# A change to a kernel

A Trainium2 kernel in raw Bass. Each change is traced through the code before it is run; then its result is given, and at the end why.

## The inputs

From the reference program:

~~~python
D_MODEL = 1024
BATCH = 1
SEQ = 256
DEPTH = 2
GRID_W = 64
CTX_LEN = 256
N_MIXERS = 2
N_HEADS = 16
HEAD_DIM = D_MODEL // N_HEADS
NA_KH = 8
NA_KW = 16
NA_QCB = NA_KW
NA_KCB = 2 * NA_KW
WA_KV_HEADS = 4
WA_GROUPS = N_HEADS // WA_KV_HEADS
WA_WINDOW = 128
WA_BLOCK = 128
D_FF = 2816
FFN_RES = 0.5
ROPE_BASE = 10000.0
N_MOD = 9
ALPHA = (2 * DEPTH) ** 0.25
BETA = (8 * DEPTH) ** -0.25
LN_EPS = 1e-5
NEG_INF = -1e30
N_NA_LAYERS = (DEPTH + 1) // 2
N_WA_LAYERS = DEPTH // 2
EPS = 1e-6
FFN_DIM = 1408
Q_BLOCK = 128
SB_HEADS = 4
SB_HEAD_DIM = 64
SB_WIDTH = SB_HEADS * SB_HEAD_DIM
ML_HEADS = 4
ML_HEAD_DIM = 128
ML_WIDTH = ML_HEADS * ML_HEAD_DIM
ML_CHUNK = 128
ML_CONV = 4
ML_FORGET_BIAS_LO = 3.0
ML_FORGET_BIAS_HI = 6.0
MLA_HEADS = 4
MLA_NOPE = 64
MLA_ROPE = 32
MLA_QK = MLA_NOPE + MLA_ROPE
MLA_V = 64
MLA_WIDTH = MLA_HEADS * MLA_V
MLA_Q_RANK = 256
MLA_KV_RANK = 128
ROPE_THETA = 10000.0
N_BRANCH = 3
N_IN = sum(w for _, w in SEGMENTS)
_drawn_inputs = setup_inputs
def setup_inputs(seed=0):
    out = dict(first_inputs(seed))
    for name, value in second_inputs(seed + 1).items():
        if name != "x":
            out[name + "_2"] = value
    return out
def setup_inputs(seed=0):
    import zlib
    import numpy as np
    out = dict(_drawn_inputs(seed))
    spreads = {}
    factors = {'b_mod': 4.81,
     'na_rpb': 8.0,
     'wa_sinks': 8.0,
     'ffn1_norm_2': 4.368,
     'mix_norm_2': 3.165,
     'ml_conv_b_2': 50.69,
     'ml_out_norm_2': 7.252,
     'mla_q_norm_2': 8.0,
     'mla_kv_norm_2': 8.0,
     'mla_q_gain_2': 8.0,
     'mla_k_gain_2': 8.0,
     'ffn2_norm_2': 5.486}
    for name, (base, spread) in spreads.items():
        noise = np.random.default_rng([zlib.crc32(name.encode()), seed]).standard_normal(out[name].shape)
        drawn = base * np.exp(spread * noise) if base else spread * noise
        out[name] = __import__('jax').numpy.asarray(drawn.astype(out[name].dtype))
    for name, factor in factors.items():
        out[name] = (out[name] * factor).astype(out[name].dtype)
    return out
~~~

## The kernel

This version passes the check below. Parts that the changes do not touch are left out, as marked.

~~~python
from contextlib import ExitStack
import numpy as np
import concourse.bass as bass
from concourse import mybir
P = 128
D = 1024
KC = D // P
S = 256
T2 = 2 * S
FF = 2816
HALF = FF // 2
FC = HALF // P
FF2 = 1408
NH = 16
HD = 64
# ... lines 16 to 26 left out
QK = 96
# ... lines 28 to 34 left out
AX = mybir.AxisListType
# ... lines 36 to 38 left out
    def up(self, label=None):
        self.n += 1
        if label is not None:
            self.book[(self.name, label)] = self.n
        return self.sem, 1
    def here(self):
        return self.sem, self.n
    def at(self, *label):
        label = label[0] if len(label) == 1 else label
        if (self.name, label) not in self.book:
            self.book.setdefault("missing", set()).add((self.name, label))
        return self.sem, self.book.get((self.name, label), 1)
def columns(*widths):
    at, out = 0, {}
# ... lines 53 to 73 left out
        at, n = cols[name]
# ... lines 75 to 130 left out
        for half in range(halves):
# ... lines 132 to 156 left out
def build(nc, A, book):
# ... lines 158 to 161 left out
    def sb(name, shape, dt=F32, scope=ctx, ahead=0):
        if ahead:
            scope.enter_context(nc.sbuf_tensor("ahead_of_" + name, [P, ahead // 4], F32))
        return scope.enter_context(nc.sbuf_tensor(name, shape, dt))
# ... lines 166 to 169 left out
    banks = ctx.enter_context(nc.psum_tensor("banks", [P, 8, 512], F32))
# ... lines 171 to 213 left out
    u2 = sb("u2", [P, KC, 2, S], F32R, scope=block2, ahead=384)
    u2hi, u2lo = u2[:, :, 0], u2[:, :, 1]
# ... lines 216 to 222 left out
    gate = sb("gate", [P, 6, S], scope=block2)
# ... lines 224 to 262 left out
        at, n = cols[name]
        return table[:, at:at + n]
    def vec2(l, name, k=0, n=1):
        at = VEC2[name][0] + k
# ... lines 267 to 271 left out
    product = sem("product_done")
    evicted = sem("product_evicted")
# ... lines 274 to 290 left out
    PE_, ACT_, DVE_, POOL_ = tally("pe_step"), tally("act_step"), tally("dve_step"), tally("pool_step")
# ... lines 292 to 302 left out
    after_norm = [ph for name, ph in phases.items() if name.endswith((".in0", ".q", ".z"))]
    split_early = {ph.u0 + 1 for ph in after_norm}
    def split_hi(act, u, it=None, early=False):
        if u >= n_units or (it is None and u in split_early and not early):
            return
        act.wait_ge(landed[u % 2], plus(16 * (u // 2 + 1), 16, it))
        if u >= 2:
            act.wait_ge(product, plus(2 * (u - 1), 4, it))
        act.copy(whi[u % 2][:, 0:unit_size[u]], raw[u % 2][:, 0:unit_size[u]]).then_inc(hi_done, 1)
    def split_lo(dve, u, it=None, early=False):
        if u >= n_units or (it is None and u in split_early and not early):
            return
        n = unit_size[u]
        dve.wait_ge(hi_done, plus(u + 1, 2, it))
        dve.tensor_tensor(wlo[u % 2][:, 0:n], raw[u % 2][:, 0:n], whi[u % 2][:, 0:n].bitcast(F32),
                          ALU.subtract).then_inc(lo_done, 1)
    def split_piece(u, piece):
        n = unit_size[u] // 2
        return slice(piece * n, (piece + 1) * n)
    def split_hi_piece(act, u, piece):
        a = split_piece(u, piece)
        if piece == 0:
            act.wait_ge(landed[u % 2], 16 * (u // 2 + 1))
            act.wait_ge(product, 2 * (u - 1))
        ins = act.copy(whi[u % 2][:, a], raw[u % 2][:, a])
        if piece:
            ins.then_inc(hi_done, 1)
        else:
            ins.then_inc(*ACT_.up(("first half hi", u)))
    def split_lo_piece(dve, u, piece):
        a = split_piece(u, piece)
        if piece:
            dve.wait_ge(hi_done, u + 1)
        else:
            dve.wait_ge(*ACT_.at("first half hi", u))
        ins = dve.tensor_tensor(wlo[u % 2][:, a], raw[u % 2][:, a], whi[u % 2][:, a].bitcast(F32), ALU.subtract)
        if piece:
            ins.then_inc(lo_done, 1)
        else:
            ins.then_inc(*DVE_.up(("first half lo", u)))
    def split_lo_half(dve, u, piece):
        a = split_piece(u, piece)
        dve.wait_ge(hi_done, u + 1)
        ins = dve.tensor_tensor(wlo[u % 2][:, a], raw[u % 2][:, a], whi[u % 2][:, a].bitcast(F32), ALU.subtract)
        if piece:
            ins.then_inc(lo_done, 1)
        else:
            ins.then_inc(*DVE_.up(("first half lo", u)))
    def sweep(e, ph, one, tail=0):
        first = min(2, ph.n)
        for i in range(first):
            one(ph.u0 + i, i, None)
        pairs = (ph.n - first - 1 - tail) // 2 if ph.n >= 8 else 0
        if pairs:
            with e.Fori(0, pairs) as it:
                for j in range(2):
                    one(ph.u0 + first + j, 2 * it + (first + j), it)
        for i in range(first + 2 * pairs, ph.n):
            one(ph.u0 + i, i, None)
    def start_unit(pe, u, it=None, per=2):
        pe.wait_ge(lo_done, plus(u + 1, per, it))
        if u >= 2:
            pe.wait_ge(evicted, plus(u - 1, per, it))
    def bank(u, half):
        return 2 * (u % 2) + half
    def cols(t, u, k, a, b):
        return t[u % 2][:, k * 256 + a:k * 256 + b]
    def in_blocks(ap):
        if ap.shape[-1] % 16:
            return ap
        return ap.rearrange("p (m l c) -> p l m c", l=4, c=4)
    def feature_major(pe, u, half, chunks, x_hi, x_lo, T, out=None, arrived=None):
        out = banks[:, bank(u, half), 0:T] if out is None else out
        out = in_blocks(out)
        for n, k in enumerate(chunks):
            if arrived is not None:
                pe.wait_ge(*arrived(k))
            w_hi, w_lo = cols(whi, u, k, half * P, half * P + P), cols(wlo, u, k, half * P, half * P + P)
            x, low = in_blocks(x_hi[:, k, 0:T]), in_blocks(x_lo[:, k, 0:T])
            pe.matmul(out, w_hi, x, start=(n == 0), stop=False)
# ... lines 383 to 388 stand in the diff
            if arrived is not None:
                pe.wait_ge(*arrived(k))
            w_hi, w_lo = cols(whi, u, k, half * P, half * P + P), cols(wlo, u, k, half * P, half * P + P)
            x = both(k)
            if n < len(chunks) - 1:
                pe.matmul(whole, w_hi, in_blocks(x), start=(n == 0), stop=False)
                pe.matmul(high, w_lo, in_blocks(x[:, 0:S]), start=False, stop=False)
            else:
                pe.matmul(high, w_lo, in_blocks(x[:, 0:S]), start=False, stop=False)
                mm = pe.matmul(whole, w_hi, in_blocks(x), start=False, stop=True)
        return mm
    def chunk_product(pe, u, half, k, x_hi, x_lo, T):
        out = in_blocks(banks[:, bank(u, half), 0:T])
        w_hi, w_lo = cols(whi, u, k, half * P, half * P + P), cols(wlo, u, k, half * P, half * P + P)
        x, low = in_blocks(x_hi[:, k, 0:T]), in_blocks(x_lo[:, k, 0:T])
        pe.matmul(out, w_hi, x, start=(k == 0), stop=False)
        pe.matmul(out, w_hi, low, start=False, stop=False)
        return pe.matmul(out, w_lo, x, start=False, stop=(k == KC - 1))
    PARTS = ((0, S), (S, T2))
    def part_product(pe, u, half, k, x_hi, x_lo, part, start, stop):
        a, b = PARTS[part]
        out = in_blocks(banks[:, bank(u, half), a:b])
        w_hi, w_lo = cols(whi, u, k, half * P, half * P + P), cols(wlo, u, k, half * P, half * P + P)
        x, low = in_blocks(x_hi[:, k, a:b]), in_blocks(x_lo[:, k, a:b])
        pe.matmul(out, w_hi, x, start=start, stop=False)
        pe.matmul(out, w_hi, low, start=False, stop=False)
        return pe.matmul(out, w_lo, x, start=False, stop=stop)
    def part_unit(pe, u, half, chunks, x_hi, x_lo, part):
        for k in range(chunks):
            mm = part_product(pe, u, half, k, x_hi, x_lo, part, k == 0, k == chunks - 1)
        return mm
    def out_in_parts_pe(pe, ph, chunks, x_hi, x_lo, s):
        u2, u3 = ph.u0 + 2, ph.u0 + 3
        for u in (u2, u3):
            start_unit(pe, u)
            for half in range(2):
                part_unit(pe, u, half, chunks, x_hi, x_lo, 0).then_inc(latent_product, 1)
        for cc in range(4, KC):
            pe.wait_ge(*DVE_.at("h part", s, cc, 0))
            part_unit(pe, u2 + (cc - 4) // 2, cc % 2, chunks, x_hi, x_lo, 1).then_inc(product, 1)
            if cc == 4:
                part_means_pe(pe, s, 0)
    def part_means_pe(pe, s, part):
        a, b = PARTS[part]
        for bank_, summed, last, ready, name in (
                (4 + 2 * part, sums[:, 0, a:b], h[:, KC - 1, a:b], h_ready(s, KC - 1, part), "mean"),
                (5 + 2 * part, sums[:, 1, a:b], squares[:, (KC - 1) % 2, a:b], ACT_.at("sq", s, KC - 1, part), "means")):
            pe.wait_ge(*POOL_.at("sum" if name == "mean" else "sq sum", s, KC - 2, part))
            pe.matmul(banks[:, bank_, a:b], c("mean1024"), summed, start=True, stop=False)
            pe.wait_ge(*ready)
            pe.matmul(banks[:, bank_, a:b], c("mean1024"), last, start=False, stop=True)\
                .then_inc(*PE_.up((name, s, part)))
    def first_latents_pe(pe, u, s):
        pe.wait_ge(*DVE_.at("first half lo", u))
        pe.wait_ge(evicted, u - 1)
        for k in range(KC):
            if k == KC // 2:
                pe.wait_ge(lo_done, u + 1)
            pe.wait_ge(*DVE_.at("u", s, k, 0))
            for half in range(2):
                mm = part_product(pe, u, half, k, uhi, ulo, 0, k == 0, k == KC - 1)
                if s == 4 and k == KC - 1:
                    mm.then_inc(product, 1)
            if k == (6 if s == 2 else 3):
                part_means_pe(pe, s, 1)
    def first_two_units_pe(pe, ph, s):
        u0, u1 = ph.u0, ph.u0 + 1
        first_latents_pe(pe, u0, s)
        start_unit(pe, u1)
        for half in range(2):
            part_unit(pe, u1, half, KC, uhi, ulo, 0)
        for k in range(KC):
            pe.wait_ge(*DVE_.at("u", s, k, 1))
            for half in range(2):
                mm = part_product(pe, u0, half, k, uhi, ulo, 1, k == 0, k == KC - 1)
                if k == KC - 1:
                    mm.then_inc(product, 1)
        for half in range(2):
            part_unit(pe, u1, half, KC, uhi, ulo, 1).then_inc(product, 1)
    UNREAD_PRODUCTS = 24
    WITH_SHIFT = S + 2
    def centred_first_unit(pe, ph, s):
# ... lines 471 to 476 left out
        for k in range(KC):
            pe.wait_ge(*DVE_.at("centred input", s, k))
            for half in range(2):
                mm = chunk_product(pe, u, half, k, uhi, ulo, WITH_SHIFT)
                if k == KC - 1:
                    mm.then_inc(product, 1)
            if k == 1:
                means_pe(pe, s, S)
    def first_unit(pe, ph, s, x_hi, x_lo, T):
        u = ph.u0
        start_unit(pe, u)
        for k in range(KC):
            pe.wait_ge(*DVE_.at("u", s, k))
            for half in range(2):
                mm = chunk_product(pe, u, half, k, x_hi, x_lo, T)
                if k == KC - 1:
                    mm.then_inc(product, 1)
# ... lines 494 to 514 left out
    def mod_load(pool, n, it=None):
# ... lines 516 to 528 left out
    def mod_products(dve, n, it=None, source=None, ready=None):
# ... lines 530 to 582 left out
    def start_units_pe(pe):
        def chunk(u, k):
            for half in range(2):
                mm = chunk_product(pe, u, half, k, uhi, ulo, T2)
                if k == KC - 1:
                    mm.then_inc(product, 1)
# ... lines 589 to 603 left out
        at = VEC1["b_mod"][0] + n
# ... lines 605 to 636 left out
    def vectors_dve(dve, chunks, *parts):
# ... lines 638 to 640 left out
        at = VEC1["b_mod"][0]
# ... lines 642 to 646 left out
        for what, s in zip(parts[0::2], parts[1::2]):
            l, j = s // 3, s % 3
            for v in range(2):
# ... lines 650 to 656 left out
                if what == "gate":
# ... lines 658 to 667 left out
    VECTORS_AFTER = {
        "L0.ffn0.in0": ((2, 3), ("gate", 0)), "L0.ffn0.in1": ((4, 5), ("in", 1, "gate", 1)),
        "L0.k": ((6, 7, 8), ("in", 2, "gate", 2)), "L0.ffn1.in0": ((9, 10), ("in", 3)),
        "L0.ffn1.in1": ((11, 12), ("gate", 3)), "L1.ffn0.in0": ((13, 14), ("in", 4, "gate", 4)),
        "L1.ffn0.in1": ((15, 16, 17), ("in", 5, "gate", 5, "in", 6))}
# ... lines 673 to 807 left out
    def layer_input_act(act, s, T, ready, scale, shift, x_hi, src=None):
        for cc in range(KC):
            if ready is not None:
                act.wait_ge(*ready(cc))
            x = h[:, cc] if src is None else src(cc)
# ... lines 813 to 866 left out
    def last_evicted(ph):
        return lambda cc: (DVE_.at("half of last unit", ph.u0) if cc == KC - 2 else (evicted, ph.u0 + cc // 2 + 1))
    def out_of(s):
        return phases[{1: "L0.ffn0.out1", 2: "L0.wo", 3: "L0.ffn1.out1", 4: "L1.ffn0.out1"}[s]]
    def h_ready(s, cc, part):
        u = out_of(s).u0 + cc // 2
        if cc < 4 or (part == 1 and cc % 2):
            return evicted, u + 1
        return DVE_.at("h part", s, cc, part)
    def add_part_dve(dve, s, cc, part, gated_by, ready):
        a, b = PARTS[part]
        u, half = out_of(s).u0 + cc // 2, cc % 2
        if part:
            dve.wait_ge(product, 2 * u + half + 1)
# ... lines 881 to 883 left out
        ins = dve.scalar_tensor_tensor(h[:, cc, a:b], banks[:, bank(u, half), a:b], gated_by(cc, part),
                                       h[:, cc, a:b], ALU.mult, ALU.add)
        if part and half:
            ins.then_inc(evicted, 1)
        else:
            ins.then_inc(*DVE_.up(("h part", s, cc, part)))
# ... lines 890 to 1024 left out
    def norm_in_parts_act(act, s):
        u0 = out_of(s).u0
        split_hi(act, u0 + 1)
        for i in range(2):
            split_hi(act, u0 + i + 2)
            for cc in (2 * i, 2 * i + 1):
                act.wait_ge(evicted, u0 + i + 1)
# ... lines 1032 to 1063 left out
        before = None if cc <= 4 else part
# ... lines 1065 to 1111 left out
    def folded_hi_act(act, s, cc):
        l, name = FOLDED[s]
        act.activation(u2hi[:, cc, 0:S], h[:, cc, 0:S], ACT.Identity, scale=vec2(l, name, cc))\
            .then_inc(*ACT_.up(("u hi", s, cc)))
    def folded_lo_dve(dve, s, cc):
        l, name = FOLDED[s]
        dve.wait_ge(*ACT_.at("u hi", s, cc))
        dve.scalar_tensor_tensor(u2lo[:, cc, 0:S], h[:, cc, 0:S], vec2(l, name, cc),
                                 u2hi[:, cc, 0:S].bitcast(F32), ALU.mult, ALU.subtract)\
# ... lines 1121 to 1130 left out
    def first_z_units_pe(pe, l, s):
        u0 = phases[f"M{l}.z"].u0
        for u in (u0, u0 + 1):
            start_unit(pe, u)
            for k in range(KC):
                pe.wait_ge(*DVE_.at("first", s, k))
                for half in range(2):
                    mm = chunk_product(pe, u, half, k, yhi, ylo, S)
                    if k == KC - 1:
                        mm.then_inc(product, 1)
# ... lines 1141 to 1144 left out
        for k in range(KC):
            pe.wait_ge(*DVE_.at("u", s, k))
            for tile in range(2):
                ts = slice(tile * P, tile * P + P)
                out = in_blocks(banks[:, bank(u, tile), 0:256])
                w, low = in_blocks(cols(whi, u, k, 0, 256)), in_blocks(cols(wlo, u, k, 0, 256))
                pe.matmul(out, u2hi[:, k, ts], w, start=(k == 0), stop=False)
                pe.matmul(out, u2hi[:, k, ts], low, start=False, stop=False)
                mm = pe.matmul(out, u2lo[:, k, ts], w, start=False, stop=(k == KC - 1))
                if k == KC - 1:
                    mm.then_inc(product, 1)
    def first_z_dve(dve, l, i):
        u, out, name = phases[f"M{l}.z"].u0 + i, (sbq, sbk)[i], ("sbq scaled", "sbk scaled")[i]
        for half in range(2):
            dve.wait_ge(product, 2 * u + half + 1)
            dve.tensor_tensor(out[:, half], banks[:, bank(u, half), 0:S], rstd[:, 0:S], ALU.mult)\
# ... lines 1161 to 1180 left out
    def last_norm1_act(act, s):
        rstd_act(act, s, S, True)
        act.wait_ge(*DVE_.at("vX", s))
        for cc in range(KC):
            act.wait_ge(*DVE_.at("n", s, cc))
            act.activation(u2hi[:, cc, 0:S], h[:, cc, 0:S], ACT.Identity, scale=vX1[:, cc:cc + 1],
# ... lines 1187 to 1207 left out
    def first_z_act(act, l):
        u = phases[f"M{l}.z"].u0
        act.wait_ge(*DVE_.at("sbq bias"))
        for half in range(2):
            act.wait_ge(*DVE_.at("sbq scaled", l, half))
            ins = act.activation(sbq[:, half], sbq[:, half], ACT.Identity, scale=HD ** -0.5, bias=vec2(l, "b_sbq", half))
        ins.then_inc(evicted, 1)
# ... lines 1215 to 1224 left out
    seen, at = {}, 0
# ... lines 1226 to 1234 left out
    folded_seen, at = {}, 0
# ... lines 1236 to 1254 left out
    def folded_in_dve(dve, name, s, buf):
        ph = phases[name]
        def one(u, i, it):
# ... lines 1258 to 1264 left out
            dve.wait_ge(product, plus(2 * u + 1, 4, it))
            if f >= 2:
                dve.wait_ge(f_split, plus(f - 1, 2, it))
            dve.tensor_tensor(buf["a"][:, u % 2, 0:S], banks[:, bank(u, 0), 0:S], rstd[:, 0:S], ALU.mult)                .then_inc(f_scaled, 1)
            dve.wait_ge(product, plus(2 * u + 2, 4, it))
            if name in SHIFTED:
                b = bank(u, 0)
                dve.tensor_copy(small[:, 2 * (u % 2):2 * (u % 2) + 2], banks[:, b:b + 2, S]).then_inc(f_shift, 1)
            dve.tensor_tensor(buf["full"][:, u % 2, 0:S], banks[:, bank(u, 1), 0:S], rstd[:, 0:S], ALU.mult)                .then_inc(evicted, 1)
            if u == ph.u0 and s != 7 and name != "L1.ffn1.in1":
                split_lo(dve, u + 2)
            dve.wait_ge(evicted, plus(u + 1, 2, it))
# ... lines 1277 to 1291 left out
    def ffn_in_pe(pe, name, s, T, x_hi, x_lo):
        ph = phases[name]
        centred = CENTRED_IN.get(name)
        def one(u, i, it):
# ... lines 1296 to 1308 left out
            for half in range(2):
                if name.startswith("L1.ffn1"):
                    feature_major(pe, u, half, range(KC), uhi, ulo, WITH_SHIFT).then_inc(product, 1)
                else:
                    feature_major(pe, u, half, range(KC), x_hi, x_lo, T).then_inc(product, 1)
        sweep(pe, ph, one)
    def ffn_in_act(act, name, T, buf):
        ph = phases[name]
        def one(u, i, it):
# ... lines 1318 to 1320 left out
            act.wait_ge(product, plus(2 * u + 1, 4, it))
            if u >= 2:
                act.wait_ge(evicted, plus(u - 1, 2, it))
            act.activation(buf["a"][:, u % 2, 0:T], banks[:, bank(u, 0), 0:T], ACT.Silu).then_inc(f_silu, 1)
            if T == S and (it is not None or u + 1 < ph.u0 + ph.n):
                split_hi(act, u + 2, it)
            act.wait_ge(evicted, plus(u + 1, 2, it))
            act.copy(buf["hi"][:, i, 0:T], buf["full"][:, u % 2, 0:T]).then_inc(f_hi, 1)
        sweep(act, ph, one, 2 if T == S else 0)
    def ffn_in_dve(dve, name, T, buf):
        ph = phases[name]
        def one(u, i, it):
# ... lines 1333 to 1335 left out
            dve.wait_ge(product, plus(2 * u + 2, 4, it))
# ... lines 1337 to 1339 left out
            dve.tensor_tensor(buf["full"][:, u % 2, 0:T], buf["a"][:, u % 2, 0:T], banks[:, bank(u, 1), 0:T],
                              ALU.mult).then_inc(evicted, 1)
# ... lines 1342 to 1351 left out
    def ffn_out_pe(pe, name, T, buf, s=None):
        ph, before = phases[name], seen[name.replace("out", "in")]
        for i in range(ph.n if s is None else 2):
            start_unit(pe, ph.u0 + i)
            for half in range(2):
                arrived = (lambda k: (f_split, before + k + 1)) if i + half == 0 else None
                if T == S and i < ph.n - 1:
                    mm = paired_tile(pe, ph.u0 + i, half, range(FC), buf["both"], arrived)
                else:
                    mm = feature_major(pe, ph.u0 + i, half, range(FC), buf["hi"], buf["lo"], T, arrived=arrived)
                mm.then_inc(product, 1)
        if s is not None:
            out_in_parts_pe(pe, ph, FC, buf["hi"], buf["lo"], s)
    def out_pe(pe, name, T, x_hi, x_lo, arrived, s=None, both=None):
        ph = phases[name]
        start_unit(pe, ph.u0)
        for k in range(KC):
            pe.wait_ge(*arrived(k))
            for half in range(2):
                mm = chunk_product(pe, ph.u0, half, k, x_hi, x_lo, T)
                if k == KC - 1:
                    mm.then_inc(product, 1)
        for i in range(1, ph.n if s is None else 2):
            start_unit(pe, ph.u0 + i)
            for half in range(2):
                if both is not None and i < ph.n - 1:
                    mm = paired_tile(pe, ph.u0 + i, half, range(KC), both)
                else:
                    mm = feature_major(pe, ph.u0 + i, half, range(KC), x_hi, x_lo, T)
                mm.then_inc(product, 1)
        if s is not None:
            out_in_parts_pe(pe, ph, KC, x_hi, x_lo, s)
    def out_act(act, name, s=None, T=None):
# ... lines 1385 to 1387 left out
        for i in range(ph.n):
# ... lines 1389 to 1392 left out
            if s in FOLDED or s in FIRST_FOLDED:
# ... lines 1394 to 1404 left out
                elif i == ph.n - 1:
# ... lines 1406 to 1418 left out
    def out_dve(dve, name, T, gated_by, ready, s=None):
        ph = phases[name]
        for i in range(2 if s in (1, 2, 3, 4) else ph.n):
# ... lines 1422 to 1429 left out
            for half in range(2):
                cc = 2 * i + half
                dve.wait_ge(product, 2 * u + half + 1)
                if ready is not None:
                    dve.wait_ge(*ready(cc))
                if T == S and in_pairs(name, i):
                    dve.scalar_tensor_tensor(h[:, cc, 0:S], banks[:, bank(u, half), S:2 * S], gated_by(cc, 0),
                                             h[:, cc, 0:S], ALU.mult, ALU.add).then_inc(*DVE_.up())
                    dve.wait_ge(*DVE_.here())
                for kind, a, b in kinds(T):
                    ins = dve.scalar_tensor_tensor(h[:, cc, a:b], banks[:, bank(u, half), a:b], gated_by(cc, kind),
                                                   h[:, cc, a:b], ALU.mult, ALU.add)
                if half == 0 and i == ph.n - 1:
                    ins.then_inc(*DVE_.up(("half of last unit", ph.u0)))
            ins.then_inc(evicted, 1)
# ... lines 1445 to 1467 left out
        after = dict(s=s + 1, T=T)
# ... lines 1469 to 1546 left out
                    p0, a = tile["at"]
# ... lines 1548 to 1592 left out
    def attention_max_dve(dve, tag, steps, n):
# ... lines 1594 to 1596 left out
        if tiles[0]["added"] is None:
            dve.tensor_reduce(lowest, banks[:, b:b + 2, 0:w], AX.X, ALU.min).then_inc(*DVE_.up((tag, "max", n, 1)))
            return
        if tag == "L0":
            dve.tensor_reduce(of_rest, banks[:, b:b + 2, S:w], AX.X, ALU.min).then_inc(*DVE_.up())
# ... lines 1602 to 1678 left out
    def qkv_pe(pe, tag, s, Tq):
        for what, T in (("q", Tq), ("k", T2)):
# ... lines 1681 to 1685 left out
            elif what == "q":
                first_latents_pe(pe, ph.u0, s)
                first = 1
            elif Tq == S:
                for k in range(KC):
                    pe.wait_ge(*DVE_.at("u", s, k, 1))
            for i in range(first, ph.n):
                start_unit(pe, ph.u0 + i)
                for half in range(2):
                    feature_major(pe, ph.u0 + i, half, range(KC), uhi, ulo, T).then_inc(product, 1)
# ... lines 1696 to 1700 left out
        for i in range(ph.n):
            u = ph.u0 + i
            start_unit(pe, u)
            for tile in range(4):
                if i == ph.n - 1:
                    before_v_tile_pe(pe, tag, tile)
                out = banks[:, bank(u, tile // 2), (tile % 2) * 256:(tile % 2) * 256 + 256]
                mm = token_major(pe, u, out, tile, 0, 256, uhi, ulo)
                if tile % 2:
                    mm.then_inc(product, 1)
        before_v_tile_pe(pe, tag, 4)
    def before_v_tile_pe(pe, tag, tile):
        if tag == "L0":
            if tile == 0:
                scores_pe(pe, tag, na_steps(), 0)
            if tile == 2:
                pe.wait_ge(evicted, phases["L0.v"].u0 + 3)
# ... lines 1718 to 1724 left out
        if tile == 4:
            pe.wait_ge(evicted, phases["L1.v"].u0)
            scores_pe(pe, tag, wa_steps(), 1)
    def qkv_act(act, tag, Tq):
        for what, T, dst, scale in (("q", Tq, qT, -HD ** -0.5), ("k", T2, kT, 1.0)):
            ph = phases[f"{tag}.{what}"]
            ahead = tag == "L1" and what == "q"
            for i in range(ph.n):
# ... lines 1733 to 1739 left out
                for half in range(2):
                    act.wait_ge(product, 2 * u + half + 1)
                    ins = act.activation(dst[:, 2 * i + half, 0:T], banks[:, bank(u, half), 0:T], ACT.Copy, scale=scale)
                ins.then_inc(evicted, 1)
# ... lines 1744 to 1748 left out
        for i in range(ph.n):
# ... lines 1750 to 1753 left out
            for half in range(2):
# ... lines 1755 to 1759 left out
                act.wait_ge(product, 2 * u + half + 1)
                ins = act.copy(vv[:, 2 * half:2 * half + 2, i * 256:(i + 1) * 256],
                               banks[:, bank(u, half), :].rearrange("p (t n) -> p t n", t=2))
                if tag == "L1" and half == 0:
                    rotated_hi_act(act, (9,))
            ins.then_inc(evicted, 1)
# ... lines 1766 to 1789 left out
    def qkv_done(e, tag):
        ph = phases[f"{tag}.v"]
        e.wait_ge(evicted, ph.u0 + ph.n)
# ... lines 1793 to 1809 left out
    def wa_rope_pe(pe, chunks):
        for j in chunks:
            pe.wait_ge(evicted, phases["L1.q"].u0 + j // 2 + 1)
# ... lines 1813 to 1853 left out
    def z_evicted(e, l, i):
        e.wait_ge(evicted, phases[f"M{l}.z"].u0 + i + 1)
# ... lines 1856 to 2097 left out
    def ml_maxima_dve(dve, l):
        tt, up = dve.tensor_tensor, DVE_.up
# ... lines 2100 to 2103 left out
        dve.tensor_reduce(slot(RMAX), rows, AX.X, ALU.max).then_inc(*up())
        tt(wb, rows, causal, ALU.add).then_inc(*up())
        dve.wait_ge(*DVE_.here())
        dve.tensor_reduce(slot(M_), wb, AX.X, ALU.max).then_inc(*up())
# ... lines 2108 to 2137 left out
        tt, up = dve.tensor_tensor, DVE_.up
# ... lines 2139 to 2365 left out
    def mla_max_dve(dve, l, n):
# ... lines 2367 to 2376 left out
        dve.tensor_reduce(small[:, i:i + 2], banks[:, late(l, n % 2), :].rearrange("p (a b) -> p a b", a=2)[:, :, 0:w],
                          AX.X, ALU.max, negate=True).then_inc(*DVE_.up(("mla max", l, n)))
# ... lines 2379 to 2391 left out
    def first_gate_pe(pe, l, half, chunks):
# ... lines 2393 to 2396 left out
        for k in chunks:
            w_hi, w_lo = cols(whi, u, k, half * P, half * P + P), cols(wlo, u, k, half * P, half * P + P)
            x, low = in_blocks(u2hi[:, k, 0:S]), in_blocks(u2lo[:, k, 0:S])
# ... lines 2400 to 2402 left out
        if chunks[-1] == KC - 1:
            mm.then_inc(product, 1)
    def gate_columns(l, tile):
        return banks[:, bank(phases[f"M{l}.z"].u0 + Z_KV, 1), 256 + 8 * tile:264 + 8 * tile]
    def gate_rows_pe(pe, l):
# ... lines 2408 to 2410 left out
        mm.then_inc(*PE_.up(("gate rows", l)))
    def gate_columns_dve(dve, l):
        dve.wait_ge(evicted, phases[f"M{l}.z"].u0 + Z_KV)
        dve.wait_ge(*PE_.at("gate rows", l))
        for tile in range(2):
            ins = dve.tensor_copy(iff[:, tile], gate_columns(l, tile))
        ins.then_inc(evicted, 1)
    def mix_pe(pe, l, s):
        ph = phases[f"M{l}.z"]
        for i in range(ph.n):
# ... lines 2421 to 2429 left out
            elif i in (Z_MLV, Z_MLV + 1):
                for tile in range(2):
                    token_major(pe, u, banks[:, bank(u, tile), 0:256], tile, 0, 256, u2hi, u2lo)\
                        .then_inc(product, 1)
            else:
                for half in range(2):
                    feature_major(pe, u, half, range(KC), u2hi, u2lo, S).then_inc(product, 1)
# ... lines 2437 to 2487 left out
    def mix_act(act, l):
        ph = phases[f"M{l}.z"]
        for i in range(ph.n):
# ... lines 2491 to 2522 left out
            if i:
                act.wait_ge(evicted, u)
            for half in range(2):
                ps = banks[:, bank(u, half), 0:S]
                act.wait_ge(product, 2 * u + half + 1)
                if i == 1:
                    act.wait_ge(*DVE_.at("sbk scaled", l, half))
                    ins = act.activation(sbk[:, half], sbk[:, half], ACT.Identity, bias=vec2(l, "b_sbk", half))
                elif i == Z_KV and half == 0:
                    ins = act.activation(ckv, ps, ACT.Identity, bias=vec2(l, "b_ckv"))
                elif i == Z_KV:
                    ins = act.activation(kr[0:QK, :], banks[0:QK, bank(u, 1), 0:S], ACT.Identity,
                                         bias=vec2(l, "b_kr")[0:QK])
                elif i < Z_CQ:
                    cc = 2 * (i - Z_CONV) + half
                    ins = act.activation(conv_in[:, cc, 3:], ps, ACT.Identity, bias=vec2(l, "b_mlqk", cc))
                elif i == Z_CQ:
                    ins = act.activation(cq[:, half], ps, ACT.Identity, bias=vec2(l, "b_cq", half))
                else:
                    cc = 2 * (i - Z_OSIG) + half
                    ins = act.activation(osig[:, cc], ps, ACT.Sigmoid, bias=vec2(l, "b_mlo", cc))
            if i == Z_KV:
                ins.then_inc(*ACT_.up(("kr", l)))
            else:
                ins.then_inc(evicted, 1)
# ... lines 2548 to 2567 left out
    def mix_dve(dve, l):
        ph = phases[f"M{l}.z"]
        for i in range(ph.n):
# ... lines 2571 to 2602 left out
            if i in (2, Z_MLV, Z_MLV + 1):
                dve.wait_ge(evicted, u)
            if i in (2, Z_MLV, Z_MLV + 1):
                for tile in range(2):
                    dst = sbv[:, tile, :] if i == 2 else mlv[:, tile, (i - Z_MLV) * 256:(i - Z_MLV + 1) * 256]
                    at = ROW2["b_sbv"][0] if i == 2 else ROW2["b_mlv"][0] + (i - Z_MLV) * 256
                    dve.wait_ge(product, 2 * u + tile + 1)
                    ins = dve.tensor_tensor(dst, banks[:, bank(u, tile), 0:256], rows2[:, l, at:at + 256], ALU.add)
                ins.then_inc(evicted, 1)
        ml_scores_dve(dve, l)
        mla_k_dve(dve, l)
        mla_max_dve(dve, l, 0)
        mla_max_dve(dve, l, 1)
        mla_probs_dve(dve, l, 0)
        ml_sum_dve(dve, l)
        ml_den_dve(dve, l)
        mla_probs_dve(dve, l, 1)
        ml_ss_dve(dve, l)
        mla_max_dve(dve, l, 2)
        ml_h_dve(dve, l)
        mla_max_dve(dve, l, 3)
        mla_probs_dve(dve, l, 2)
        ml_y_dve(dve, l, 0)
        mla_probs_dve(dve, l, 3)
        split_lo(dve, phases[f"M{l}.merge"].u0 + 1)
        ml_y_dve(dve, l, 1)
        ml_y_lo_dve(dve, l, 0)
        split_lo(dve, phases[f"M{l}.merge"].u0 + 2)
        ml_y_lo_dve(dve, l, 1)
        mla_y_dve(dve, l)
    def mix_pool(pool, l):
        ph = phases[f"M{l}.ffn0.out0"]
        pool.wait_ge(evicted, ph.u0 + ph.n)
        pool.dma_start(w_q[:], A["mla_wq_up"][l]).then_inc(mla_loaded, 16)
        pool.dma_start(w_kv[:], A["mla_wkv_up"][l]).then_inc(mla_loaded, 16)
        pool.memset(conv_in[:, :, 0:3], 0.0).then_inc(*POOL_.up(("conv pad", l)))
    def merge_waits(pe, l):
        for r in range(2):
            pe.wait_ge(*DVE_.at("sb y", l, r))
            pe.wait_ge(*DVE_.at("ml y done", l, r))
    rope_angle, rope_turns = silu_a2[0:QK, 0, :], silu_a2[0:QK, 1, :]
    rope_reduced = (hidden2[0:QK, 0, :], hidden2[0:QK, 1, :])
    TURN, MAGIC = 2 * np.pi, float(1.5 * 2 ** 23)
    TURN_1 = float(np.float32(6.28125))
    TURN_2 = float(np.float32(np.round((TURN - TURN_1) * 2 ** 21) / 2 ** 21))
    TURN_3 = float(np.float32(TURN - TURN_1 - TURN_2))
    def rope_angles_dve(dve):
        dve.wait_ge(block2_loaded, 16 * N_BLOCK2)
        dve.tensor_copy(rope_angle, positions[:]).then_inc(*DVE_.up())
        for l in range(2):
            b = vec2(l, "b_sbq", 0, 2)
            dve.tensor_scalar(b, b, HD ** -0.5, None, ALU.mult).then_inc(*DVE_.up("sbq bias"))
        dve.wait_ge(*DVE_.here())
        dve.tensor_scalar(rope_angle, rope_angle, c("inv_freq")[0:QK], None, ALU.mult).then_inc(*DVE_.up("angles"))
    def rope_reduce_dve(dve, j):
        quarter, r, turns, up = 0.25 * j, rope_reduced[j], rope_turns, DVE_.up
        dve.wait_ge(*DVE_.at("angles") if j == 0 else DVE_.at("reduced", 0))
        dve.tensor_scalar(turns, rope_angle, float(1 / TURN), quarter, ALU.mult, ALU.add).then_inc(*up())
        dve.wait_ge(*DVE_.here())
        dve.tensor_scalar(turns, turns, MAGIC, None, ALU.add).then_inc(*up())
        dve.wait_ge(*DVE_.here())
        dve.tensor_scalar(turns, turns, MAGIC, None, ALU.subtract).then_inc(*up())
        dve.wait_ge(*DVE_.here())
        dve.scalar_tensor_tensor(r, turns, -TURN_1, rope_angle, ALU.mult, ALU.add).then_inc(*up())
        for x in (TURN_2, TURN_3):
            dve.wait_ge(*DVE_.here())
            dve.scalar_tensor_tensor(r, turns, -x, r, ALU.mult, ALU.add).then_inc(*up())
        dve.wait_ge(*DVE_.here())
        dve.tensor_scalar(r, r, float(quarter * TURN), 3.1415925, ALU.add, ALU.min).then_inc(*up())
        dve.wait_ge(*DVE_.here())
        dve.tensor_scalar(r, r, -3.1415925, None, ALU.max).then_inc(*up(("reduced", j)))
    def rope_tables_act(act):
        act.wait_ge(*DVE_.at("reduced", 1))
        act.activation(rope_s[:], rope_reduced[0], ACT.Sin).then_inc(*ACT_.up())
        act.activation(rope_c[:], rope_reduced[1], ACT.Sin).then_inc(*ACT_.up("rope tables"))
    def merge_pe(pe, l):
        ph = phases[f"M{l}.merge"]
        for i in range(1, ph.n):
            u = ph.u0 + i
            start_unit(pe, u)
            if i == 2:
                pe.wait_ge(*DVE_.at("mla y", l))
            if i == 3:
# ... lines 2686 to 2692 stand in the diff
                feature_major(pe, u, half, range(2, 6), yhi, ylo, S, out=banks[:, b, S:2 * S])
                feature_major(pe, u, half, range(6, 8), yhi, ylo, S, out=banks[:, 4 + half, 0:S])\
                    .then_inc(product, 1)
    def merged_act(act, l, g):
        for half in range(2):
            act.wait_ge(*POOL_.at("merged", l, g, half))
            act.copy(mhi[:, 2 * g + half, :], gated[:, half, 0, :]).then_inc(*ACT_.up(("merged hi", l, g, half)))
    def merge_act(act, l):
        ph = phases[f"M{l}.merge"]
        for i in range(ph.n):
            u, g, j = ph.u0 + i, i // 4, i % 4
            if i > 1:
                split_hi(act, u + 1)
            if j == 1 and g:
                merged_act(act, l, g - 1)
            if j == 3:
                continue
# ... lines 2710 to 2720 stand in the diff
        for half in range(2):
            if half and g == 3:
                split_lo_half(dve, phases[f"M{l}.wo"].u0 + 1, 0)
            dve.wait_ge(*ACT_.at("merged hi", l, g, half))
            dve.tensor_tensor(mlo[:, 2 * g + half, :], gated[:, half, 0, :],
                              mhi[:, 2 * g + half, :].bitcast(F32), ALU.subtract)\
                .then_inc(*DVE_.up(("merged lo", l, 2 * g + half)))
    def merge_dve(dve, l):
        ph = phases[f"M{l}.merge"]
        for i in range(ph.n):
            u, g, j = ph.u0 + i, i // 4, i % 4
            if i > 1:
                split_lo(dve, u + 1)
# ... lines 2734 to 2741 stand in the diff
                dve.wait_ge(product, 2 * u + half + 1)
                for b in range(3):
                    src = banks[:, bank(u, half), b * S:(b + 1) * S] if b < 2 else banks[:, 4 + half, 0:S]
                    ins = dve.tensor_tensor(gated[:, half, b, :], gate[:, 2 * b + half, :], src, ALU.mult)
                    if b < 2 or half == 0:
                        ins.then_inc(*DVE_.up(("gated", l, g, half)))
                    else:
                        ins.then_inc(evicted, 1)
        merged_dve(dve, l, 3)
        split_lo_half(dve, phases[f"M{l}.wo"].u0 + 1, 1)
    def merge_pool(pool, l):
        ph = phases[f"M{l}.merge"]
        for g in range(4):
            for half in range(2):
                if half == 0:
                    pool.wait_ge(*DVE_.at("gated", l, g, 0))
                else:
                    pool.wait_ge(evicted, ph.u0 + 4 * g + 4)
                pool.tensor_tensor(gated[:, half, 0, :], gated[:, half, 0, :], gated[:, half, 1, :], ALU.add)\
                    .then_inc(*POOL_.up())
                pool.wait_ge(*POOL_.here())
                pool.tensor_tensor(gated[:, half, 0, :], gated[:, half, 0, :], gated[:, half, 2, :], ALU.add)\
                    .then_inc(*POOL_.up(("merged", l, g, half)))
    def store_output(sp):
        ph = phases["M1.ffn1.out0"]
        for i in range(ph.n - 1):
            sp.wait_ge(evicted, ph.u0 + i + 1)
            sp.dma_start(A["out"][:, 2 * i:2 * i + 2], h[:, 2 * i:2 * i + 2, 0:S]).then_inc(stored, 16)
        sp.wait_ge(*DVE_.at("half of last unit", ph.u0))
        sp.dma_start(A["out"][:, KC - 2:KC - 1], h[:, KC - 2:KC - 1, 0:S]).then_inc(stored, 16)
        sp.wait_ge(evicted, n_units)
        sp.dma_start(A["out"][:, KC - 1:KC], h[:, KC - 1:KC, 0:S]).then_inc(stored, 16)
        sp.wait_ge(stored, 16 * (ph.n + 1))
    block = ctx.enter_context(nc.Block())
    @block.sync
    def _(sp):
        start_loads(sp)
        for name, ph in phases.items():
            sweep_loads(sp, ph)
        store_output(sp)
    @block.tensor
    def _(pe):
        start_units_pe(pe)
        block1_ffn("pe", pe, "L0.ffn0", 0, T2)
        qkv_pe(pe, "L0", 1, T2)
        qkv_done(pe, "L0")
        attention_pe(pe, "L0", na_steps())
        out_pe(pe, "L0.wo", T2, uhi, ulo, lambda k: DVE_.at("L0", "out", k), 2)
        block1_ffn("pe", pe, "L0.ffn1", 2, T2)
        block1_ffn("pe", pe, "L1.ffn0", 3, T2)
        qkv_pe(pe, "L1", 4, S)
        qkv_done(pe, "L1")
        attention_pe(pe, "L1", wa_steps())
        out_pe(pe, "L1.wo", S, uhi, ulo, lambda k: DVE_.at("L1", "out", k))
        block1_ffn("pe", pe, "L1.ffn1", 5, S)
        for l in range(2):
            s = 7 + 3 * l
            ffn_in_pe(pe, f"M{l}.ffn0.in0", s, S, u2hi, u2lo)
            ffn_out_pe(pe, f"M{l}.ffn0.out0", S, NARROW)
            mix_pe(pe, l, s + 1)
            merge_pe(pe, l)
            out_pe(pe, f"M{l}.wo", S, mhi, mlo, lambda k: DVE_.at("merged lo", l, k),
                   both=lambda k: m2[:, k].rearrange("p a b -> p (a b)"))
            ffn_in_pe(pe, f"M{l}.ffn1.in0", s + 2, S, u2hi, u2lo)
            ffn_out_pe(pe, f"M{l}.ffn1.out0", S, NARROW)
    @block.scalar
    def _(act):
        start_act(act)
        block1_ffn("act", act, "L0.ffn0", 0, T2)
        qkv_act(act, "L0", T2)
        act.wait_ge(mod_done, MODS_BEFORE_ATTENTION)
        attention_act(act, "L0", na_steps(), uhi, 2)
        norm_in_parts_act(act, 2)
        block1_ffn("act", act, "L0.ffn1", 2, T2)
        block1_ffn("act", act, "L1.ffn0", 3, T2)
        qkv_act(act, "L1", S)
        attention_act(act, "L1", wa_steps(), uhi, 1)
        out_act(act, "L1.wo", 5, S)
        rstd_act(act, 5, S, True)
        block1_ffn("act", act, "L1.ffn1", 5, S)
        last_norm1_act(act, 6)
        for dst, src in ((k2, "const2"), (rows2, "rows2"), (positions, "positions")):
            act.dma_start(dst[:], A[src]).then_inc(block2_loaded, 16)
        for l in range(2):
# ... lines 2826 to 2829 left out
            norm2_act(act, s + 1, l, "mix_norm", u2hi)
# ... lines 2831 to 2837 left out
    def _(dve):
# ... lines 2839 to 2851 left out
        for l in range(2):
# ... lines 2853 to 2856 left out
            norm2_dve(dve, s + 1, l, "mix_norm", u2hi, u2lo)
# ... lines 2858 to 2893 left out
def lay_out(a):
# ... lines 2895 to 2929 left out
    GATES = 3240
# ... lines 2931 to 2937 left out
    gates = w[..., GATES:].reshape(2, D, 3, 4, 256)
    ups = np.concatenate([n["w_up_sb_2"], n["w_up_ml_2"], n["w_up_mla_2"]], 1).reshape(2, D, 4, 256)
    for l in range(2):
        for j in range(4):
            merge += [gates[l, :, br, j] for br in range(3)] + [ups[l, :, j]]
# ... lines 2943 to 2979 left out
~~~

## The check

Each version is built for the chip and then run in the instruction-level simulator with its race detector on. The run must end, and the outputs must be finite and agree with the reference within bounds. A version can fail by a data race, a semaphore race, a deadlock, NaN or inf, wrong values, a read of memory that it has not written, or a refusal by the build. The simulator fills memory that was never written with NaN and refuses most reads of bytes that still belong to an earlier tile.

## Change 1, to the kernel above

~~~diff
--- before.py
+++ after.py
@@ -383,6 +383,8 @@
             pe.matmul(out, w_hi, low, start=False, stop=False)
             mm = pe.matmul(out, w_lo, x, start=False, stop=(n == len(chunks) - 1))
         return mm
+    def both_u2(k):
+        return u2[:, k].rearrange("p a b -> p (a b)")
     def paired_tile(pe, u, half, chunks, both, arrived=None):
         high, whole = in_blocks(banks[:, bank(u, half), 0:S]), in_blocks(banks[:, bank(u, half), 0:2 * S])
         for n, k in enumerate(chunks):
@@ -2686,7 +2688,7 @@
                 merge_waits(pe, l)
             for half in range(2):
                 if i % 4 < 3:
-                    feature_major(pe, u, half, range(KC), u2hi, u2lo, S).then_inc(product, 1)
+                    paired_tile(pe, u, half, range(KC), both_u2).then_inc(product, 1)
                     continue
                 b = bank(u, half)
                 feature_major(pe, u, half, range(0, 2), yhi, ylo, S, out=banks[:, b, 0:S])
@@ -2710,11 +2712,21 @@
             if j == 0 and g:
                 act.wait_ge(evicted, u)
             for half in range(2):
-                act.wait_ge(product, 2 * u + half + 1)
-                src = banks[:, bank(u, half), 0:S] if i else banks[:, 5, half * S:(half + 1) * S]
+                if i:
+                    if half:
+                        act.wait_ge(evicted, u + 1)
+                    else:
+                        act.wait_ge(*DVE_.at("gate joined", l, i))
+                    src = gate[:, 2 * j + half, :]
+                else:
+                    act.wait_ge(product, 2 * u + half + 1)
+                    src = banks[:, 5, half * S:(half + 1) * S]
                 ins = act.activation(gate[:, 2 * j + half, :], src, ACT.Sigmoid,
                                      bias=vec2(l, "b_gates", 8 * j + 2 * g + half))
-            ins.then_inc(evicted, 1)
+            if i == 0:
+                ins.then_inc(evicted, 1)
+            elif j == 2:
+                ins.then_inc(*ACT_.up(("gates", l, g)))
         split_hi(act, phases[f"M{l}.wo"].u0 + 1)
         merged_act(act, l, 3)
     def merged_dve(dve, l, g):
@@ -2734,8 +2746,17 @@
             if j == 1 and g:
                 merged_dve(dve, l, g - 1)
             if j < 3:
+                for half in range(2 if i else 0):
+                    b = bank(u, half)
+                    dve.wait_ge(product, 2 * u + half + 1)
+                    ins = dve.tensor_reduce(gate[:, 2 * j + half, :], banks[:, b, :].rearrange("p (a b) -> p b a", a=2),
+                                            AX.X, ALU.add)
+                    if half:
+                        ins.then_inc(evicted, 1)
+                    else:
+                        ins.then_inc(*DVE_.up(("gate joined", l, i)))
                 continue
-            dve.wait_ge(evicted, u)
+            dve.wait_ge(*ACT_.at("gates", l, g))
             if g:
                 dve.wait_ge(*DVE_.at("merged lo", l, 2 * g - 1))
             for half in range(2):
~~~

### Trace

1. Diff hunks in order.
 - `both_u2(k)`: a new view of `u2[:, k]`, shape [128, 2, 256] flattened to [128, 512].
 - `merge_pe`, `i % 4 < 3`: `feature_major` on columns 0:256 becomes `paired_tile` on columns 0:512 of `bank(u, half)`; `product` still rises once per half.
 - `merge_act`: for `i > 0` the source moves from PSUM to `gate`, in place. The waits become "gate joined" (half 0) and `evicted >= u + 1` (half 1). ACT raises `evicted` only for `i == 0`, and "gates" at `j == 2`.
 - `merge_dve`: for `i > 0, j < 3`, DVE waits on `product`, reduces the bank into `gate` and raises "gate joined" or `evicted`. At `j == 3`, `dve.wait_ge(evicted, u)` becomes a wait on "gates".

2. Is the new matmul operand whole and legal? `u2` is `[P, KC, 2, S]`, so `u2[:, k]` is 512 adjacent elements, high then low. `in_blocks` takes 512 since 512 % 16 = 0. The output is 512 fp32, exactly one 2 KiB bank, the limit that the Trainium skill's PSUM page gives for one matmul.

3. Does the arithmetic close? For k = 0, `pe.matmul(whole, w_hi, ...)` with `start=True` covers all 512 columns, then `high` adds `w_lo` times x_hi. For k = 7 `high` comes first, then `whole` with `stop=True`. Columns 0:256 hold w_hi·x_hi + w_lo·x_hi; columns 256:512 hold w_hi·x_lo. Their sum is the three products `feature_major` formed, so the value is unchanged apart from rounding.

4. Is the reduce legal? `banks[:, b, :].rearrange("p (a b) -> p b a", a=2)` is [128, 256, 2], reduced over the last axis to [128, 256], the shape of `gate[:, 2 * j + half, :]`. It has one PSUM input and an fp32 SBUF output on VectorE, which may read PSUM. Partition 0 starts both sides.

5. Does ACT read joined data? For i = 1, half 0 waits on "gate joined", raised by the half 0 reduce. Half 1 waits on `evicted >= u0 + 2`, where u0 is the merge's first unit. At entry `evicted` is u0, and i = 0 and i = 1 add one each, so two increments are needed; ACT's own precedes this wait. For later units `evicted` comes only from DVE. ACT's read is thus ordered after the reduce.

6. Can DVE overwrite `gate` while it is in use? At i = 4 DVE writes slots 0 and 1. ACT's last touch of the previous contents was in group 0, and DVE waited at i = 3 on `ACT_.at("gates", l, 0)`, carried by ACT's last instruction of i = 2; ScalarE is strict FIFO. DVE's own reads of slots 0 and 1 at i = 3 precede the i = 4 write in its FIFO, with other multiplies between for slot 0. The same holds at i = 8 and i = 12.

7. Does anything cycle? At i = 2 DVE's `split_lo(u + 1)` needs ACT's `split_hi(u0 + 3)`, which ACT issues after i = 1. ACT's i = 1 needs only DVE's i = 1, which needs PE's u0 + 1. `split_hi(u0 + 3)` needs `product >= 2 * (u0 + 2)`, the products through u0 + 1. PE's u0 + 2 needs `evicted >= u0 + 1`. At i = 3 DVE needs "gates", which needs DVE's i = 2. No cycle appears.

8. What did the removed waits order? Formerly ACT raised `evicted` for i = 0, 1 and 2 in its own order; DVE raised it for i = 3 after `dve.wait_ge(evicted, u)`; ACT at j = 0 of the next group waited `evicted >= u`. Each handover between engines had a wait. Now i = 0 is raised by ACT and i = 1 by DVE. Does something order the first before the second?

9. DVE's path to its i = 1 increment: at i = 0 `merge_dve` does nothing (`range(2 if i else 0)` is empty, then `continue`). At i = 1 it runs no split (`if i > 1`) and no `merged_dve` (`j == 1 and g` is false). It waits `product >= 2 * (u0 + 1) + 1`, reduces, waits one more and raises `evicted`. No wait on ACT's i = 0 stands there.

10. Could PE carry the order? For u0 + 1, `start_unit` waits `lo_done >= u0 + 2` and `evicted >= u0`. The latter is met by the units before the merge; ACT's i = 0 would make u0 + 1. `lo_done` comes from `split_lo` in `mix_dve`, behind a `hi_done` that does not belong to `merge_act`'s i = 0: `merge_act` splits only from i = 2. So PE can finish u0 + 1 before ACT runs its two sigmoids from bank 5. Bank 5 differs from `bank(u0 + 1, half)`, so no bank reuse supplies an edge.

11. Who waits at the ambiguous value? PE's `start_unit(u0 + 2)` waits `evicted >= u0 + 1`. Either ACT's i = 0 increment or DVE's i = 1 increment can meet it, unordered. That is a wait that different increments can meet. The tail of `mix_act` and `mix_dve` is left out, but `mix_act`'s code before `merge_act` cannot wait for its later i = 0 increment, and `mix_dve` likely has no such wait.

12. Does data suffer? If DVE comes first, PE fills `bank(u0 + 2)` = `bank(u0)`, while ACT reads bank 5, so no collision follows. Bank 5 is rewritten at i = 3, after `evicted >= u0 + 2`. DVE's i = 2 increment follows `hi_done` from ACT's `split_hi(u0 + 3)`, issued after i = 0, so any two increments that include i = 2 imply i = 0. Values are safe; only the semaphore count is ambiguous.

13. Weighing: arithmetic, shapes, `gate` reuse and liveness close. The unordered pair on `evicted` at each merge's start does not, and it stands in the wait structure whatever the timing. The forecast is that the race detector reports a semaphore race on `evicted` around units u0 and u0 + 1, first in layer 0 of the second block.

Verdict before the run: it fails with a semaphore race (chance of passing: 17 in 100).

### Result

The version failed with a semaphore race.

~~~text
SemaphoreRace: DVE (I-21640) increments semaphore 105:product_evicted from 175 to 176 and is not ordered after PE (I-10295)'s wait for it >= 175, which can be met by Activation (I-16648) (incremented it to 175) and also by this update: on hardware the wait may pass after either.
~~~

## Trying a fix

Steps 8 to 11 found this: with u0 = 174, PE's wait for 175 in `start_unit(u0 + 2)` can be met by ACT's i = 0 increment or DVE's i = 1 increment. DVE needs an edge after ACT's increment; `evicted >= u` at i = 1 supplies it.

~~~diff
--- before.py
+++ after.py
@@ -2747,4 +2747,6 @@
                 merged_dve(dve, l, g - 1)
             if j < 3:
+                if i == 1:
+                    dve.wait_ge(evicted, u)
                 for half in range(2 if i else 0):
                     b = bank(u, half)
~~~

The new wait counts ACT's increment to u0 + 1, so DVE's to u0 + 2 follows an increment that PE's wait counted. Every later merge increment comes from DVE in order. ACT's i = 0 needs nothing from DVE's i = 1, so no cycle should arise. The risk left is a hidden fault: the full 512-column banks may meet an earlier use of columns 256:512 in left-out code. Chance of passing: 82 in 100.

The patched version failed with a data race.

~~~text
RaceCondition: Single-core race (core 0)
WRITE(gate) without proper synchronization with prior op READ(gate) which is DVE instruction #1824, but this WRITE is only synchronized with DVE instructions through #1823.
Prior Instruction I-21652 : DVE TensorTensor wait:S[product_done]>=355 out=[dt.float32@gated_set:[[1536, 128], [1, 256]]] in=[dt.float32@gate_set:[[1536, 128], [1, 256]], dt.float32@banks_set+1024:[[4096, 128], [1, 256]]] op=AluOpType.mult  update:S[dve_step]++1
Current Instruction I-21662 : DVE TensorReduce wait:S[product_done]>=357 out=[dt.float32@gate_set:[[1536, 128], [1, 256]]] in=[dt.float32@banks_set:[[4096, 128], [1, 256], [256, 2]]] op=AluOpType.add axis=AxisListType.X  update:S[dve_step]++1
~~~

### A second try, on top of the first

The semaphore race is gone; a second fault that it hid now shows. I-21652 waits `product >= 355`, so u = 177, i = 3: DVE's multiply reads `gate` slot 0. I-21662 waits for 357, so u = 178, i = 4: the change's `tensor_reduce` writes that slot. The read is DVE #1824; the write is synchronized only through #1823. Step 6 rested on queue order, which the detector refuses. PE's products for u = 178 need `evicted >= 177`, before i = 3's increment, and `lo_done >= 179`, from DVE's `split_lo` at i = 3, which stands ahead of the multiplies. A repair needs DVE to wait on its own reads: `evicted >= u` at i = 4 is met by i = 3's last multiply, behind every read of slots 0 to 5. Groups 2 and 3 have the same slip, so `if i:` replaces `if i == 1:` and covers all.

~~~diff
--- before.py
+++ after.py
@@ -2747,5 +2747,5 @@
                 merged_dve(dve, l, g - 1)
             if j < 3:
-                if i == 1:
+                if i:
                     dve.wait_ge(evicted, u)
                 for half in range(2 if i else 0):
~~~

At i = 4, 8 and 12 the wait now takes in DVE's last multiply of the group before, so the reads of all six slots are finished. At other units it counts an increment DVE itself has already issued, and at i = 1 it stays ACT's. Nothing later is awaited, so no cycle forms. Each count is reached in one order. A further hazard in left-out code or in a later phase is the remaining risk. Chance of passing: 85 in 100.

The patched version passed the check.

The run confirms both orders in the simulator, though not on a chip, which was not tried. `if i:` cures both faults by a real wait. It is needed at i = 1, 4, 8 and 12; at i = 2, 5, 6, 9, 10, 13 and 14 it orders more than needed, since DVE waits for its own last reduce. What it gives up is overlap, such as DVE's i = 1 reduce beside ACT's two sigmoids.

## Why change 1 failed

The rule of the first fault: an increment that a wait did not count is safe when it is ordered after that wait, or after the increments that the wait counted; DVE's at i = 1 was after neither. The passing kernel raised `evicted` from ACT for i = 0, 1 and 2, one in-order queue.

The rule of the second: for the detector, an engine that writes what it read earlier must have a wait or an explicit drain before the write that covers the read; its place in the queue is not enough. The passing kernel had ACT write `gate`, behind `act.wait_ge(evicted, u)` at `if j == 0 and g`, which waited for DVE's multiplies of the group before. The change moved the first write to DVE and left that wait on ACT, where it comes too late for the reduce.

For the first fault, on the printed lines only the checker objects: early, PE would write `bank(u0 + 2)`, in banks 0 to 3, while ACT reads bank 5, which is next written after `evicted >= u0 + 2`. Chip behaviour was not run.

The trace in hindsight. Steps 8 to 11 decided the first failure, above all step 9: nothing on DVE's way to its i = 1 increment waits for ACT's i = 0.

Step 6 is where the trace went wrong. It took "precede the i = 4 write in its FIFO" as enough for DVE's own reads, and the detector refused that; "The same holds at i = 8 and i = 12" carries the slip on, and step 13 repeats it in "`gate` reuse". ACT's side of step 6, the wait on "gates", holds.

Step 11 has a false statement: "The tail of `mix_act` and `mix_dve` is left out". Only `mix_act`'s tail is; `mix_dve` is printed to its end at `mla_y_dve(dve, l)`. The conclusion does not depend on it.

Step 13's "first in layer 0" agrees with the first message, which names no layer: counted from the printed widths, 174 units come before the second block's first merge (76 and 70 in the first block's two layers, then 15 and 13), and layer 1's merge starts later.

The patched version keeps the matmul, reduce and in-place sigmoid of steps 2 to 5, so the simulator accepts them. Step 10's entry count rests partly on left-out lines, and the first message agrees with it.

To carry over. When a change moves increments of a shared counting semaphore from one engine to another, check at each handover that the new engine's increment is ordered after every wait that it could meet too soon, or after the increments that such a wait counts, here the old engine's last; a wait on a third engine's products supplies that order only if those products come after that wait or after those increments. When it moves a buffer's first write to another engine, see that a wait before the new write covers the buffer's earlier readers, even when the readers are on the new writer's own queue.
